# A change to a kernel

A Trainium2 kernel in Tile for eight cores. Each change is traced through the code before it is run; then its result is given, and at the end why.

## The inputs

From the reference program:

~~~python
D_MODEL = 2048
BATCH = 1
SEQ = 256
DEPTH = 1
CHUNK = 64
Q_BLOCK = 128
POOL_WINDOWS = (2, 4, 8, 16)
POOL_GROUPS = 4
POOL_WIDTH = D_MODEL // 2
POOL_GROUP_DIM = POOL_WIDTH // POOL_GROUPS
N_HEADS = 8
HEAD_DIM = D_MODEL // 32
V_DIM = 2 * HEAD_DIM
QK_WIDTH = N_HEADS * 2 * HEAD_DIM
ATTN_WIDTH = N_HEADS * V_DIM
N_BRANCHES = 2
IN_COLS = POOL_WIDTH + 2 * QK_WIDTH + ATTN_WIDTH + N_BRANCHES * D_MODEL
NUM_BUCKETS = 32
MAX_DISTANCE = 128
PEER_HEADS = 8
N_KEYS = 128
N_EXPERTS = N_KEYS * N_KEYS
PEER_KEY_DIM = 256
PEER_HALF = PEER_KEY_DIM // 2
PEER_TOPK = 16
PEER_TOKEN_BLOCK = 128
PLE_DIM = 256
ALPHA = (2 * DEPTH) ** 0.25
BETA = (8 * DEPTH) ** -0.25
LN_EPS = 1e-5
MASK_VALUE = -1e30
kernel_name = "hybrid_pool_diffattn_peer_deepnorm"
_drawn_inputs = setup_float32
def setup_float32(seed: int = 0) -> dict:
    key = jax.random.key(0)
    ks = jax.random.split(key, 32)
    f32 = jnp.float32
    nrm = lambda k, shape, s: jax.random.normal(k, shape, f32) * s
    L, D = DEPTH, D_MODEL
    return {
        "x": nrm(ks[0], (BATCH, SEQ, D), 1.0),
        "p": nrm(ks[1], (DEPTH, BATCH, SEQ, PLE_DIM), 1.0),
        "ln_in_g": 1.0 + nrm(ks[2], (D,), 0.02),
        "ln_in_b": nrm(ks[3], (D,), 0.02),
        "w_in": nrm(ks[4], (L, D, IN_COLS), D ** -0.5),
        "pool_grp_w": nrm(ks[5], (L, POOL_GROUPS, POOL_GROUP_DIM, POOL_GROUP_DIM), POOL_GROUP_DIM ** -0.5),
        "pool_scale": 1.0 + nrm(ks[6], (L, POOL_WIDTH), 0.1),
        "lambda_q1": nrm(ks[7], (L, HEAD_DIM), 0.1),
        "lambda_k1": nrm(ks[8], (L, HEAD_DIM), 0.1),
        "lambda_q2": nrm(ks[9], (L, HEAD_DIM), 0.1),
        "lambda_k2": nrm(ks[10], (L, HEAD_DIM), 0.1),
        "subln_g": 1.0 + nrm(ks[11], (L, V_DIM), 0.02),
        "w_branch_pool": nrm(ks[12], (L, POOL_WIDTH, D), POOL_WIDTH ** -0.5 * BETA),
        "w_branch_attn": nrm(ks[13], (L, ATTN_WIDTH, D), ATTN_WIDTH ** -0.5 * BETA),
        "gate_b": nrm(ks[14], (L, N_BRANCHES, D), 0.1),
        "w_out": nrm(ks[15], (L, D, D), D ** -0.5 * BETA),
        "ln1_g": 1.0 + nrm(ks[16], (L, D), 0.02),
        "ln1_b": nrm(ks[17], (L, D), 0.02),
        "peer_wq": nrm(ks[18], (L, D, PEER_HEADS * PEER_KEY_DIM), D ** -0.5),
        "peer_keys1": nrm(ks[19], (L, N_KEYS, PEER_HALF), PEER_HALF ** -0.5),
        "peer_keys2": nrm(ks[20], (L, N_KEYS, PEER_HALF), PEER_HALF ** -0.5),
        "peer_u": nrm(ks[21], (L, N_EXPERTS, D), D ** -0.5),
        "peer_v": nrm(ks[22], (L, N_EXPERTS, D), BETA),
        "ple_w": nrm(ks[23], (L, PLE_DIM, D), PLE_DIM ** -0.5 * BETA),
        "ple_gate_w": nrm(ks[24], (L, D, D), D ** -0.5),
        "ln2_g": 1.0 + nrm(ks[25], (L, D), 0.02),
        "ln2_b": nrm(ks[26], (L, D), 0.02),
        "rel_bias": nrm(ks[27], (NUM_BUCKETS, N_HEADS), 0.5),
    }
def setup_float32(seed=0):
    import zlib
    import numpy as np
    out = dict(_drawn_inputs(seed))
    spreads = {}
    factors = {'lambda_k1': 187.576,
     'lambda_q2': 5.488,
     'lambda_k2': 8.0,
     'subln_g': 4.167,
     'ln2_g': 20.352,
     'ln2_b': 21.593,
     'lambda_q1': 27.642}
    for name, (base, spread) in spreads.items():
        noise = np.random.default_rng([zlib.crc32(name.encode()), seed]).standard_normal(out[name].shape)
        drawn = base * np.exp(spread * noise) if base else spread * noise
        out[name] = __import__('jax').numpy.asarray(drawn.astype(out[name].dtype))
    for name, factor in factors.items():
        out[name] = (out[name] * factor).astype(out[name].dtype)
    return out
def setup_inputs():
    return {k: jnp.asarray(v).astype(jnp.bfloat16) for k, v in setup_float32(0).items()}
~~~

## The kernel

This version passes the check below.

~~~python
from collections import deque
import numpy as np
import concourse.bass as bass
from concourse import mybir
BF = mybir.dt.bfloat16
F32 = mybir.dt.float32
U32 = mybir.dt.uint32
OP = mybir.AluOpType
ACT = mybir.ActivationFunctionType
AX = mybir.AxisListType
ALPHA = 2.0 ** 0.25
DEPTH = 3
YP = ((0, 6), (6, 12), (12, 16))
FP = ((0, 6), (6, 10), (10, 14), (14, 16))
EPS = 1e-5
ALL8 = ("core_a", "core_b", "hbm")
BUCKET_STARTS = [0, 1, 2, 3, 4, 5, 6, 7, 8, 12, 16, 23, 32, 46, 64, 91]
WINDOWS = (2, 4, 8, 16)
def input_shard_spec():
    return {
        "w_branch_pool": (None, None, ALL8),
        "w_branch_attn": (None, None, ALL8),
        "gate_b": (None, None, ALL8),
        "w_out": (None, ALL8, None),
        "peer_wq": (None, None, ALL8),
        "peer_u": (None, ALL8, None),
        "peer_v": (None, ALL8, None),
        "ple_w": (None, None, ALL8),
        "ple_gate_w": (None, None, ALL8),
        "rel_bias": (None, ALL8),
    }
def _constants():
    import ml_dtypes
    bf = ml_dtypes.bfloat16
    ident = np.eye(128, dtype=np.float32)
    flip = ident[:, ::-1]
    iota = np.tile(np.arange(128, dtype=np.float32)[None, :], (128, 1))
    misc = np.concatenate([ident, flip, iota], axis=1).astype(bf)
    rel = np.arange(512) - 255
    n = np.abs(rel)
    bucket = np.searchsorted(np.array(BUCKET_STARTS), n, side="right") - 1 + 16 * (rel > 0)
    onehot = (np.arange(32)[:, None] == bucket[None, :]).astype(bf)
    t = np.arange(256)
    pool = np.zeros((8, 256, 256), np.float32)
    for c in range(8):
        w = WINDOWS[c // 2]
        cnt = np.minimum(t + 1, w).astype(np.float32)
        inside = (t[:, None] <= t[None, :]) & (t[:, None] > t[None, :] - w)
        pool[c] = inside / cnt[None, :] - np.eye(256)
    return misc, onehot, pool.astype(bf)
def kernel(tc, ins, outs):
    nc = tc.nc
    misc_np, onehot_np, pool_np = _constants()
    misc_d = nc.inline_tensor(misc_np, name="c_misc")
    onehot_d = nc.inline_tensor(onehot_np, name="c_onehot")
    pool_d = nc.inline_tensor(pool_np, name="c_pool")
    pid = nc.sync.partition_id()
    K = 1024
    with (
        tc.sbuf_pool(name="big", bufs=1) as big,
        tc.sbuf_pool(name="small", bufs=1) as small,
        tc.psum_pool(name="pacc", bufs=4) as pacc,
        tc.psum_pool(name="ptr", bufs=2) as ptr,
        tc.psum_pool(name="psm", bufs=2) as psm,
        tc.tile_pool(name="dram", bufs=1, space=bass.MemoryType.DRAM) as dram,
        tc.manual_schedule(),
    ):
        def at(kb, shape, dt, name):
            return big.tile(shape, dt, name=name, offset=int(kb * K))
        def acc():
            return pacc.tile([128, 512], F32, name="acc")
        def tr():
            return ptr.tile([128, 1024], BF, name="tr")
        def sm():
            return psm.tile([128, 512], F32, name="sm")
        queue = []
        def load(out, in_):
            d = nc.sync.dma_start(out=out, in_=in_)
            if len(queue) >= DEPTH:
                tc.add_manual_dep(
                    d.ins, queue[-DEPTH].ins.name,
                    mybir.DependencyInfo(mybir.DependencyClass.Sync, mybir.DependencyReason.DATA),
                    reason="bounded load queue",
                )
            queue.append(d)
        fillers = deque()
        def pump(ns):
            while fillers and ns > 0:
                cost, emit = fillers.popleft()
                emit()
                ns -= cost
        uT = at(0, [128, 16, 2048], BF, "uT")
        win = at(64, [128, 16, 1024], BF, "win")
        xt = at(96, [128, 2, 2048], BF, "xt")
        xh = at(104, [128, 2, 2048], BF, "xh")
        xnT = at(178, [128, 16, 256], BF, "xnT")
        mixg = at(128, [128, 8, 256], BF, "mixg")
        ypT = at(186, [128, 8, 256], BF, "ypT")
        yag = at(132, [128, 8, 256], BF, "yag")
        wbp = at(96, [128, 8, 256], BF, "wbp")
        wba = at(100, [128, 8, 256], BF, "wba")
        wout = at(104, [128, 2, 2048], BF, "wout")
        grpw = at(190, [128, 8, 256], BF, "grpw")
        ident = small.tile([128, 384], BF, name="ident")
        idt = ident[:, 0:128]
        flip = ident[:, 128:256]
        iota = ident[:, 256:384]
        Pm = at(120, [128, 2, 256], BF, "Pm")
        xs = ins["x"]
        for t in range(2):
            for hf in range(2):
                load(
                    xt[:, t, hf * 1024:(hf + 1) * 1024],
                    xs[0, t * 128:(t + 1) * 128, hf * 1024:(hf + 1) * 1024],
                )
        nc.scalar.dma_start(out=ident[:], in_=misc_d[:, :])
        rows_a = small.tile([32, 128], BF, name="rows_a")
        for i, nm in enumerate(("ln_in_g", "ln_in_b")):
            nc.scalar.dma_start(
                out=rows_a[16 * i:16 * i + 16, :], in_=ins[nm][:].flatten().rearrange("(c p) -> c p", p=128)
            )
        oh_b = at(199.25, [32, 512], BF, "oh_b")
        nc.scalar.dma_start(out=oh_b[:], in_=onehot_d[:, :])
        rb = small.tile([32, 1], BF, name="rb")
        nc.scalar.dma_start(out=rb[:], in_=ins["rel_bias"][:, :], allow_slow_non_contiguous=True)
        rows = at(198, [128, 128], BF, "rows")
        nc.gpsimd.memset(rows[:], 0.0)
        for i, nm in enumerate(("ln1_g", "ln1_b", "ln2_g", "ln2_b")):
            nc.scalar.dma_start(
                out=rows[32 + 16 * i:48 + 16 * i, :], in_=ins[nm][:].flatten().rearrange("(c p) -> c p", p=128)
            )
        nc.scalar.dma_start(
            out=rows[96:104, :], in_=ins["pool_scale"][0, :].flatten().rearrange("(c p) -> c p", p=128)
        )
        nc.scalar.dma_start(
            out=rows[104:108, :], in_=ins["gate_b"][0, :, :].rearrange("b (c p) -> (b c) p", p=128)
        )
        nc.scalar.dma_start(out=rows[108:109, :], in_=ins["subln_g"][0:1, :])
        lam_in = at(198.25, [128, 4, 64], BF, "lam_in")
        for i, nm in enumerate(("lambda_q1", "lambda_k1", "lambda_q2", "lambda_k2")):
            nc.scalar.dma_start(out=lam_in[:, i, :], in_=ins[nm][0, :].flatten().partition_broadcast(128))
        w3 = ins["w_in"][0, :, :].rearrange("(c p) n -> p c n", p=128)
        for c0 in range(0, 16, 8):
            for dst, src in ((256, 1024), (384, 2048), (128, 3072), (0, 0)):
                load(win[:, c0:c0 + 8, dst:dst + 128], w3[:, c0:c0 + 8, bass.ds(pid * 128 + src, 128)])
        pid_a = nc.scalar.partition_id()
        nc.scalar.dma_start(
            out=Pm[:], in_=pool_d[bass.ds(pid_a, 1), :, :].rearrange("o (t p) n -> p (o t) n", p=128)
        )
        nc.scalar.preload_act_table(ACT.Exp)
        eps_c = small.tile([128, 1], F32, name="eps_c")
        nc.gpsimd.memset(eps_c[:], EPS)
        mhalf = small.tile([128, 1], F32, name="mhalf")
        nc.gpsimd.memset(mhalf[:], -0.5)
        ones_f = small.tile([128, 128], F32, name="ones_f")
        nc.gpsimd.memset(ones_f[:], 1.0 / 2048.0)
        cols_ap = tr()
        nc.tensor.transpose(cols_ap[:, 0:32], rows_a[:], idt[0:32, 0:32])
        cols_a = small.tile([128, 32], F32, name="cols_a")
        nc.vector.tensor_copy(cols_a[:], cols_ap[:, 0:32])
        g_in, b_in = cols_a[:, 0:16], cols_a[:, 16:32]
        def rsqrt(out, in_, eps, n):
            nc.gpsimd.tensor_scalar(in_, in_, eps, None, OP.add)
            nc.gpsimd.tensor_tensor(out, in_, mhalf[0:n, :], OP.pow)
        st = [at(201.75 + t / 8, [128, 4, 6], F32, f"st{t}") for t in range(2)]
        mv = small.tile([128, 2, 2], F32, name="mv")
        rstd = small.tile([128, 2], F32, name="rstd")
        warm = sm()
        for j in range(10):
            nc.tensor.matmul(warm[:, :], xt[:, 0, 0:128], xt[:, 0, 0:512], start=True, stop=True)
        for t in range(2):
            for j in range(4):
                nc.vector.bn_stats(st[t][:, j, :], xt[:, t, j * 512:(j + 1) * 512])
            nc.vector.bn_aggr(mv[:, t, :], st[t][:])
            rsqrt(rstd[:, t:t + 1], mv[:, t, 1:2], EPS, 128)
        for t in range(2):
            nc.vector.tensor_scalar(
                xh[:, t, :], xt[:, t, :], mv[:, t, 0:1], rstd[:, t:t + 1], OP.subtract, OP.mult
            )
        for c2 in range(4):
            tp = tr()
            for c in range(4):
                for t in range(2):
                    nc.tensor.transpose(
                        tp[:, c * 256 + t * 128:c * 256 + t * 128 + 128],
                        xh[:, t, (c2 * 4 + c) * 128:(c2 * 4 + c + 1) * 128],
                        idt,
                    )
            for c in range(4):
                k = c2 * 4 + c
                if c % 2 == 0:
                    nc.vector.tensor_scalar(
                        xnT[:, k, :], tp[:, c * 256:(c + 1) * 256], g_in[:, k:k + 1], b_in[:, k:k + 1], OP.mult, OP.add
                    )
                else:
                    nc.scalar.activation(
                        xnT[:, k, :], tp[:, c * 256:(c + 1) * 256], ACT.Identity,
                        bias=b_in[:, k:k + 1], scale=g_in[:, k:k + 1],
                    )
        bv_p = sm()
        nc.tensor.matmul(bv_p[0:1, :], rb[:], oh_b[:], start=True, stop=True)
        bv = at(200.25, [1, 512], BF, "bv")
        nc.scalar.copy(bv[:], bv_p[0:1, :])
        bv_d = dram.tile([512], BF, name="bv_d")
        nc.scalar.dma_start(out=bv_d[:].unsqueeze(0), in_=bv[:])
        biasH = at(121, [128, 2, 256], BF, "biasH")
        for t in range(2):
            src = bv_d[:]
            hank = bass.AP(tensor=src.tensor, offset=src.offset + 128 - 128 * t, ap=[[1, 128], [1, 256 if t else 128]])
            nc.scalar.dma_start(out=biasH[:, t, 0:(256 if t else 128)], in_=hank)
        for dst, src in ((512, 4096), (768, 6144)):
            for c0 in range(0, 16, 8):
                load(win[:, c0:c0 + 8, dst:dst + 256], w3[:, c0:c0 + 8, bass.ds(pid * 256 + src, 256)])
        xo = at(186, [32, 2048], BF, "xo")
        load(xo[:], xs[0, bass.ds(pid * 32, 32), :])
        sto = small.tile([32, 4, 6], F32, name="sto")
        agb = small.tile([128, 32], F32, name="agb")
        u3 = ins["peer_u"][0].rearrange("(e p) d -> e p d", p=128)
        uraw = {}
        def load_u(e, kb):
            uraw[e] = at(kb, [128, 2048], BF, f"ur{e}")
            load(uraw[e][:], u3[e])
        halves = []
        def flip_u(e):
            for h in range(2):
                box = {}
                def one(k, h=h, box=box):
                    if k == 0:
                        box["tp"] = tr()
                    tp = box["tp"]
                    nc.tensor.transpose(
                        tp[:, k * 128:(k + 1) * 128], uraw[e][:, (h * 8 + k) * 128:(h * 8 + k + 1) * 128], idt
                    )
                    if k == 7:
                        dst = uT[:, h * 8:h * 8 + 8, e * 128:(e + 1) * 128]
                        src = tp[:].rearrange("p (k e) -> p k e", k=8)
                        if len(halves) % 5 in (0, 2, 4):
                            nc.vector.tensor_copy(dst, src)
                        else:
                            nc.scalar.copy(dst, src)
                        halves.append(e)
                for k in range(8):
                    fillers.append((66, lambda k=k, one=one: one(k)))
        load(grpw[:], ins["pool_grp_w"][0].rearrange("g (k p) n -> p (g k) n", p=128))
        load(wbp[:], ins["w_branch_pool"][0].rearrange("(c p) n -> p c n", p=128))
        load(wba[:], ins["w_branch_attn"][0].rearrange("(c p) n -> p c n", p=128))
        wo3 = ins["w_out"][0].rearrange("(c p) n -> p c n", p=128)
        wout_loaded = []
        gt = at(126, [128, 4, 256], BF, "gt")
        gates_done = []
        def gate(j):
            box = {}
            def one(k):
                if k == 0:
                    box["p"] = acc()
                g_p = box["p"]
                nc.tensor.matmul(
                    g_p[:, 0:256], win[:, k, 512 + j * 128:640 + j * 128], xnT[:, k, :], start=k == 0, stop=k == 15
                )
                if k == 15:
                    gates_done.append(j)
                    nc.scalar.activation(gt[:, j, :], g_p[:, 0:256], ACT.Tanh, bias=hgb[:, j:j + 1], scale=0.5)
            for k in range(16):
                fillers.append((131, lambda k=k: one(k)))
        env = {}
        def small_setup():
            cols_p = tr()
            nc.tensor.transpose(cols_p[:, 0:128], rows[:], idt)
            cols = small.tile([128, 128], F32, name="cols")
            nc.vector.tensor_copy(cols[:], cols_p[:, 0:128])
            g1, b1 = cols[:, 32:48], cols[:, 48:64]
            g2 = cols[:, 64:80]
            hgb = small.tile([128, 4], F32, name="hgb")
            nc.vector.tensor_scalar(hgb[:], cols[:, 104:108], 0.5, None, OP.mult)
            subg = small.tile([128, 1], F32, name="subg")
            nc.vector.tensor_scalar(subg[:], cols[:, 108:109], 0.8 * 128.0 ** 0.5, None, OP.mult)
            lprod = at(198.75, [128, 2, 64], F32, "lprod")
            for i in range(2):
                nc.vector.tensor_tensor(lprod[:, i, :], lam_in[:, 2 * i, :], lam_in[:, 2 * i + 1, :], OP.mult)
            lsum = small.tile([128, 2], F32, name="lsum")
            nc.vector.reduce_sum(lsum[:], lprod[:], AX.X)
            lexp = small.tile([128, 2], F32, name="lexp")
            nc.scalar.activation(lexp[:], lsum[:], ACT.Exp)
            nlam = small.tile([128, 1], F32, name="nlam")
            nc.vector.scalar_tensor_tensor(
                nlam[:], lexp[:, 1:2], -0.2, lexp[:, 0:1], OP.add, OP.subtract
            )
            nc.vector.memset(biasH[64:128, 0, 64:128], -1e30)
            nc.vector.memset(biasH[64:128, 1, 192:256], -1e30)
            env.update(cols=cols, g1=g1, b1=b1, g2=g2, hgb=hgb, subg=subg, nlam=nlam)
        a_xv = [acc() for _ in range(2)]
        a_qk = [acc() for _ in range(2)]
        for k in range(16):
            if k == 8:
                small_setup()
            for t in range(2):
                nc.tensor.matmul(
                    a_xv[t][:, 0:256], xnT[:, k, t * 128:(t + 1) * 128], win[:, k, 0:256],
                    start=k == 0, stop=k == 15,
                )
            for j in range(2):
                nc.tensor.matmul(
                    a_qk[j][:, 0:256], win[:, k, 256 + 128 * j:384 + 128 * j], xnT[:, k, :],
                    start=k == 0, stop=k == 15,
                )
        cols, g1, b1, g2, hgb, subg, nlam = (
            env[n] for n in ("cols", "g1", "b1", "g2", "hgb", "subg", "nlam")
        )
        xv = at(122, [128, 2, 256], BF, "xv")
        qkT = at(123, [128, 2, 256], BF, "qkT")
        nc.vector.tensor_scalar(qkT[:, 0, :], a_qk[0][:, 0:256], 0.125, None, OP.mult)
        nc.scalar.copy(qkT[:, 1, :], a_qk[1][:, 0:256])
        nc.vector.tensor_copy(xv[:, 0, :], a_xv[0][:, 0:256])
        nc.scalar.copy(xv[:, 1, :], a_xv[1][:, 0:256])
        yaT = at(124.5, [128, 256], BF, "yaT")
        ys = [at(194 + b / 2, [128, 8, e - b, 32], BF, f"ys{b}") for b, e in YP]
        yr = [at(136 + b / 2, [128, 8, e - b, 32], BF, f"yr{b}") for b, e in YP]
        x1g = [at(144 + 4 * i, [128, 8, 8, 32], BF, f"x1g{i}") for i in range(2)]
        x1s = at(123, [128, 16, 32], BF, "x1s")
        def x1(k):
            return x1g[k // 8][:, :, k % 8, :]
        sk = at(131, [16, 8, 96], BF, "sk")
        rk = at(177, [128, 96], BF, "rk")
        er = at(176, [128, 8, 64], BF, "er")
        Gs = at(186, [128, 8, 16, 32], BF, "Gs")
        Gr = at(152, [128, 8, 16, 32], BF, "Gr")
        fs = [at(186 + b / 2, [128, 8, e - b, 32], BF, f"fs{b}") for b, e in FP]
        fr = [at(160 + b / 2, [128, 8, e - b, 32], BF, f"fr{b}") for b, e in FP]
        zo = at(132, [128, 512], BF, "zo")
        og = [at(168 + 4 * i, [128, 8, 256], BF, f"og{i}") for i in range(2)]
        shared = [mixg, yag, *yr, *x1g, rk, er, Gr, *fr, *og]
        with tc.collective(
            replica_groups=[list(range(8))], shared_outs=[s[:] for s in shared], sems=len(shared)
        ) as cc:
            sems = iter(cc.sems)
            def send(out, in_, **kw):
                s = next(sems)
                inc = cc.remote_dma_broadcast_einops(out[:], in_, remote_sem=s, **kw)
                cc.wait_inc(s, inc, acquire=[out[:]])
            nmx = small.tile([128, 2, 2], F32, name="nmx")
            zs = small.tile([128, 2, 2], F32, name="zs")
            prs = [at(196 + 2 * t, [128, 2, 256], F32, f"pr{t}") for t in range(2)]
            aa = at(194, [128, 2, 256], BF, "aa")
            aT = at(125, [128, 2, 256], BF, "aT")
            load(wout[:], wo3)
            load_u(0, 112)
            load_u(1, 116)
            for j in range(4):
                gate(j)
            fillers.append((1, lambda: [load_u(e, 64 + 4 * (e - 4)) for e in range(4, 12)]))
            for e in range(2):
                flip_u(e)
            fillers.append((0, lambda: load_u(2, 112)))
            fillers.append((0, lambda: load_u(3, 116)))
            scs = []
            for t in range(2):
                km = 128 * (t + 1)
                sc = [acc(), acc()]
                scs.append(sc)
                for a in range(2):
                    nc.tensor.matmul(
                        sc[a][:, 0:km], flip, biasH[:, t, 0:km], start=True, stop=False
                    )
                    nc.tensor.matmul(
                        sc[a][:, 0:km], qkT[64 * a:64 * a + 64, 0, t * 128:(t + 1) * 128],
                        qkT[64 * a:64 * a + 64, 1, 0:km], start=False, stop=True,
                    )
            mix = at(124, [128, 256], BF, "mix")
            mx_p = sm()
            for t in range(2):
                nc.tensor.matmul(mx_p[:, 0:256], xv[:, t, 0:128], Pm[:, t, :], start=t == 0, stop=t == 1)
            nc.scalar.copy(mix[:], mx_p[:, 0:256])
            send(mixg, mix[:], repeat="R p f -> S p R f")
            aT_p = sm()[:].bitcast(BF)
            kms = (128, 256)
            for t in range(2):
                mx = small.tile([128, 2], F32, name=f"mx{t}")
                for a in range(2):
                    nc.vector.reduce_max(mx[:, a:a + 1], scs[t][a][:, 0:kms[t]], AX.X)
                nc.vector.tensor_scalar(nmx[:, t, :], mx[:], -1.0, None, OP.mult)
                for a in range(2):
                    nc.scalar.activation(
                        prs[t][:, a, 0:kms[t]], scs[t][a][:, 0:kms[t]], ACT.Exp, bias=nmx[:, t, a:a + 1],
                        accum_out=zs[:, t, a:a + 1],
                    )
            for t in range(2):
                km, pr = kms[t], prs[t]
                rz = small.tile([128, 2], F32, name=f"rz{t}")
                nc.vector.reciprocal(rz[:], zs[:, t, :])
                rl = small.tile([128, 1], F32, name=f"rl{t}")
                nc.vector.tensor_tensor(rl[:], rz[:, 1:2], nlam[:], OP.mult)
                nc.vector.tensor_scalar(pr[:, 1, 0:km], pr[:, 1, 0:km], rl[:], None, OP.mult)
                nc.vector.scalar_tensor_tensor(
                    aa[:, t, 0:km], pr[:, 0, 0:km], rz[:, 0:1], pr[:, 1, 0:km], OP.mult, OP.add
                )
                pump(2100 if t == 0 else 500)
                for kt in range(t + 1):
                    nc.tensor.transpose(
                        aT_p[:, kt * 256 + t * 128:kt * 256 + t * 128 + 128], aa[:, t, kt * 128:(kt + 1) * 128], idt
                    )
                nc.vector.tensor_copy(
                    aT[:, 0:t + 1, t * 128:(t + 1) * 128],
                    aT_p[:, 0:512].rearrange("p (k q) -> p k q", k=2)[:, 0:t + 1, t * 128:(t + 1) * 128],
                )
            yT_p = sm()[:].bitcast(BF)
            yns = []
            for t in range(2):
                if t == 1:
                    pump(400)
                o_p = acc()
                for kt in range(t + 1):
                    nc.tensor.matmul(
                        o_p[:, 0:128], aT[:, kt, t * 128:(t + 1) * 128], xv[:, kt, 128:256],
                        start=kt == 0, stop=kt == t,
                    )
                sq = at(195.5, [128, 128], F32, "sq")
                ms = small.tile([128, 1], F32, name=f"ms{t}")
                nc.scalar.activation(sq[:], o_p[:, 0:128], ACT.Square, accum_out=ms[:])
                ra = small.tile([128, 1], F32, name=f"ra{t}")
                rsqrt(ra[:], ms[:], 128.0 * EPS, 128)
                yn = at(195 + t * 0.25, [128, 128], BF, f"yn{t}")
                yns.append((yn, o_p, ra))
            for t in range(2):
                yn, o_p, ra = yns[t]
                nc.vector.tensor_scalar(yn[:], o_p[:, 0:128], ra[:], None, OP.mult)
            pump(1300)
            for t in range(2):
                nc.tensor.transpose(yT_p[:, t * 128:(t + 1) * 128], yns[t][0][:], idt)
            nc.vector.tensor_scalar(yaT[:], yT_p[:, 0:256], subg[:], None, OP.mult)
            send(yag, yaT[:], repeat="R p f -> S p R f")
            for j in range(4):
                nc.vector.bn_stats(sto[:, j, :], xo[:, j * 512:(j + 1) * 512])
            nc.vector.tensor_scalar(agb[:], cols_a[:], ALPHA, None, OP.mult)
            so = small.tile([32, 4], F32, name="so")
            nc.vector.bn_aggr(so[:, 0:2], sto[:])
            rsqrt(so[:, 1:2], so[:, 1:2], EPS, 32)
            dgo = at(201, [32, 2, 32], F32, "dgo")
            for i in range(2):
                nc.vector.tensor_scalar(dgo[:, i, :], ident[0:32, 0:32], so[:, i:i + 1], 2048.0, OP.mult, OP.mult)
            xo_p = tr()
            for k in range(16):
                nc.tensor.transpose(xo_p[:, k * 32:(k + 1) * 32], xo[:, k * 128:(k + 1) * 128], ident[0:32, 0:32])
            while len(gates_done) < 4:
                pump(1)
            pump(1)
            for j2 in range(4):
                yp_p = acc()
                for o in range(2):
                    j = 2 * j2 + o
                    for kk in range(2):
                        nc.tensor.matmul(
                            yp_p[:, o * 256:(o + 1) * 256], grpw[:, 2 * j2 + kk, o * 128:(o + 1) * 128],
                            mixg[:, 2 * j2 + kk, :], start=kk == 0, stop=kk == 1,
                        )
                for o in range(2):
                    j = 2 * j2 + o
                    if o:
                        nc.scalar.activation(
                            ypT[:, j, :], yp_p[:, o * 256:(o + 1) * 256], ACT.Copy, scale=cols[:, 96 + j:97 + j]
                        )
                    else:
                        nc.vector.tensor_scalar(
                            ypT[:, j, :], yp_p[:, o * 256:(o + 1) * 256], cols[:, 96 + j:97 + j], None, OP.mult
                        )
            nc.scalar.preload_act_table(ACT.Sqrt)
            for e in range(2, 12):
                flip_u(e)
            m0 = at(120, [128, 2, 256], F32, "m0")
            m1 = at(196, [128, 2, 256], F32, "m1")
            mb = at(122, [128, 2, 256], BF, "mb")
            bp_p = acc()
            for o in range(2):
                for k in range(8):
                    nc.tensor.matmul(
                        bp_p[:, o * 256:(o + 1) * 256], wbp[:, k, o * 128:(o + 1) * 128], ypT[:, k, :],
                        start=k == 0, stop=k == 7,
                    )
            for o in range(2):
                nc.vector.scalar_tensor_tensor(
                    m0[:, o, :], gt[:, o, :], 1.0, bp_p[:, o * 256:(o + 1) * 256], OP.add, OP.mult
                )
            xno = at(202, [128, 16, 32], F32, "xno")
            bc_p = sm()
            nc.tensor.matmul(
                bc_p[:, 0:64], ones_f[0:32, :], dgo[:].rearrange("p a b -> p (a b)"), start=True, stop=True
            )
            bco = at(201.25, [128, 2, 32], F32, "bco")
            nc.vector.tensor_copy(bco[:].rearrange("p a b -> p (a b)"), bc_p[:, 0:64])
            def b16(ap):
                return ap.unsqueeze(1).to_broadcast([128, 16, 32])
            def c32(ap):
                return ap.unsqueeze(2).to_broadcast([128, 16, 32])
            nc.vector.tensor_tensor(
                xno[:], xo_p[:, 0:512].rearrange("p (k t) -> p k t", k=16), b16(bco[:, 0, :]), OP.subtract
            )
            nc.vector.tensor_tensor(xno[:], xno[:], b16(bco[:, 1, :]), OP.mult)
            nc.vector.tensor_tensor(xno[:], xno[:], c32(agb[:, 0:16]), OP.mult)
            nc.vector.tensor_tensor(xno[:], xno[:], c32(agb[:, 16:32]), OP.add)
            pump(300)
            ba_ps = [acc(), acc()]
            for o in range(2):
                ba_p = ba_ps[o]
                for k in range(8):
                    nc.tensor.matmul(
                        ba_p[:, 0:256], wba[:, k, o * 128:(o + 1) * 128], yag[:, k, :],
                        start=k == 0, stop=k == 7,
                    )
                nc.vector.scalar_tensor_tensor(
                    m1[:, o, :], gt[:, 2 + o, :], 1.0, ba_p[:, 0:256], OP.add, OP.mult
                )
                nc.vector.tensor_tensor(mb[:, o, :], m0[:, o, :], m1[:, o, :], OP.add)
            pump(1000)
            x1own = at(96, [128, 16, 32], F32, "x1own")
            pstA = at(124, [128, 16, 2, 32], F32, "pst")
            for p4, (b, e) in enumerate(YP):
                for h2 in range((e - b) // 2):
                    y_p = acc()
                    for o in range(2):
                        k = b + h2 * 2 + o
                        for kk in range(2):
                            nc.tensor.matmul(
                                y_p[:, o * 256:(o + 1) * 256], wout[:, kk, k * 128:(k + 1) * 128], mb[:, kk, :],
                                start=kk == 0, stop=kk == 1,
                            )
                    dst = ys[p4][:, :, 2 * h2:2 * h2 + 2, :].rearrange("p s k t -> p k s t")
                    src = y_p[:].rearrange("p (k s t) -> p k s t", k=2, s=8)
                    if h2 % 2 == 0:
                        nc.scalar.activation(dst, src, ACT.Copy, scale=0.5)
                    else:
                        nc.vector.tensor_scalar(dst, src, 0.5, None, OP.mult)
                send(yr[p4], ys[p4][:], rearrange="R p S k t -> S p R k t")
            def norm(nm, recv, pieces, res, pst, kb, gaps):
                t_p = sm()
                done = []
                for piece, (b, e), gap in zip(recv, pieces, gaps):
                    n = e - b
                    pump(gap)
                    s_p = sm()
                    for r in range(8):
                        nc.tensor.matmul(
                            s_p[:, 0:32 * n], idt, piece[:, r, :, :].rearrange("p k t -> p (k t)"),
                            start=r == 0, stop=r == 7,
                        )
                    nc.vector.tensor_tensor(
                        pst[:, b:e, 0, :], s_p[:, 0:32 * n].rearrange("p (k t) -> p k t", k=n), res[:, b:e, :], OP.add
                    )
                    nc.scalar.activation(pst[:, b:e, 1, :], pst[:, b:e, 0, :], ACT.Square)
                    if e == 16:
                        pump(500)
                    done.extend(range(b, e))
                    for k in done if e == 16 else ():
                        nc.tensor.matmul(
                            t_p[:, 0:64], ones_f[:], pst[:, k, :, :].rearrange("p a t -> p (a t)"),
                            start=k == 0, stop=k == 15,
                        )
                mur = at(kb, [128, 2, 32], F32, f"mur{nm}")
                nc.vector.tensor_copy(mur[:, 0, :], t_p[:, 0:32])
                m2 = at(kb + 0.25, [128, 32], F32, f"m2{nm}")
                nc.vector.tensor_tensor(m2[:], mur[:, 0, :], mur[:, 0, :], OP.mult)
                nc.vector.scalar_tensor_tensor(m2[:], t_p[:, 32:64], EPS, m2[:], OP.add, OP.subtract)
                nc.scalar.activation(m2[:], m2[:], ACT.Sqrt)
                nc.vector.reciprocal(mur[:, 1, :], m2[:])
                return mur
            def bk(ap, n=8):
                return ap.unsqueeze(1).to_broadcast([128, n, 32])
            mur = norm("a", yr, YP, xno, pstA, 195.5, (1500, 500, 1500))
            xc = at(120, [128, 16, 32], F32, "xc")
            for i in range(2):
                h = slice(8 * i, 8 * i + 8)
                nc.vector.tensor_tensor(xc[:, h, :], pstA[:, h, 0, :], bk(mur[:, 0, :]), OP.subtract)
                nc.vector.tensor_tensor(xc[:, h, :], xc[:, h, :], bk(mur[:, 1, :]), OP.mult)
                nc.vector.tensor_tensor(
                    xc[:, h, :], xc[:, h, :], g1[:, h].unsqueeze(2).to_broadcast([128, 8, 32]), OP.mult
                )
                nc.vector.tensor_tensor(
                    x1s[:, h, :], xc[:, h, :], b1[:, h].unsqueeze(2).to_broadcast([128, 8, 32]), OP.add
                )
                send(x1g[i], x1s[:, h, :], repeat="R p k t -> S p R k t")
            nc.vector.tensor_tensor(x1own[:], xc[:], b1.unsqueeze(2).to_broadcast([128, 16, 32]), OP.add)
            base = at(141, [128, 16, 32], F32, "base")
            nc.vector.tensor_scalar(base[:], x1own[:], ALPHA, None, OP.mult)
            nc.scalar.preload_act_table(ACT.Exp)
            wq = at(186, [128, 16, 256], BF, "wq")
            load(wq[:], ins["peer_wq"][0].rearrange("(c p) n -> p c n", p=128))
            load_u(12, 112)
            load_u(13, 116)
            for e in (12, 13):
                flip_u(e)
            plg = at(178, [128, 16, 256], BF, "plg")
            load(plg[:], ins["ple_gate_w"][0].rearrange("(c p) n -> p c n", p=128))
            plw = at(202, [128, 2, 256], BF, "plw")
            load(plw[:], ins["ple_w"][0].rearrange("(c p) n -> p c n", p=128))
            pn = at(123, [128, 2, 256], BF, "pn")
            load(pn[:], ins["p"][0, 0].rearrange("(t p) n -> p t n", p=128))
            kn = at(124, [128, 2, 128], BF, "kn")
            load(kn[:, 0, :], ins["peer_keys1"][0])
            load(kn[:, 1, :], ins["peer_keys2"][0])
            kT = at(177.25, [128, 2, 128], BF, "kT")
            pT = at(203, [128, 2, 256], BF, "pT")
            pump(7000)
            load_u(14, 64)
            load_u(15, 68)
            for e in (14, 15):
                flip_u(e)
            tp = tr()
            for i in range(2):
                nc.tensor.transpose(tp[:, i * 128:(i + 1) * 128], kn[:, i, :], idt)
                for t in range(2):
                    nc.tensor.transpose(
                        tp[:, 256 + i * 256 + t * 128:384 + i * 256 + t * 128], pn[:, t, i * 128:(i + 1) * 128], idt
                    )
            nc.vector.tensor_copy(kT[:].rearrange("p a b -> p (a b)"), tp[:, 0:256])
            nc.vector.tensor_copy(pT[:].rearrange("p a b -> p (a b)"), tp[:, 256:768])
            hg = at(194, [128, 16, 256], BF, "hg")
            hbox = {}
            def expert(e):
                while halves.count(e) < 2:
                    pump(1)
                if e % 2 == 0:
                    hbox["p"] = acc()
                h_p = hbox["p"]
                o = e % 2
                for k in range(16):
                    nc.tensor.matmul(
                        h_p[:, o * 256:(o + 1) * 256], uT[:, k, e * 128:(e + 1) * 128], x1(k),
                        start=k == 0, stop=k == 15,
                    )
                if o:
                    nc.scalar.activation(
                        hg[:, e - 1:e + 1, :].rearrange("p a b -> p (a b)"), h_p[:], ACT.Gelu
                    )
            vv = [None] * 16
            v3 = ins["peer_v"][0].rearrange("(e p) d -> e p d", p=128)
            def load_v(*order):
                for e in order:
                    ve_ = at(64 + 4 * e, [128, 2048], BF, f"v{e}")
                    load(ve_[:], v3[e])
                    vv[e] = ve_
            qT = at(143, [128, 2, 256], BF, "qT")
            qL = at(135, [128, 2, 256], BF, "qL")
            for i in range(2):
                q_p = acc()
                for k in range(16):
                    nc.tensor.matmul(
                        q_p[:, 0:256], wq[:, k, i * 128:(i + 1) * 128], x1(k),
                        start=k == 0, stop=k == 15,
                    )
                nc.scalar.copy(qT[:, i, :], q_p[:, 0:256])
                nc.vector.tensor_tensor(qL[:, i, :], q_p[:, 0:256], qT[:, i, :], OP.subtract)
            load_v(8, 9, 2, 3, 4, 5, 6, 7, 12, 13, 14, 15)
            expert(0)
            pks = []
            for t in range(2):
                s_p = sm()
                for i in range(2):
                    for qq in (qT, qL):
                        nc.tensor.matmul(
                            s_p[:, i * 128:(i + 1) * 128], qq[:, i, t * 128:(t + 1) * 128], kT[:, i, :],
                            start=qq is qT, stop=qq is qL,
                        )
                s = at(128 + 4 * t, [128, 2, 128], F32, f"s_sb{t}")
                nc.scalar.copy(s[:].rearrange("p a b -> p (a b)"), s_p[:, 0:256])
                v16 = at(133 + (0 + 832 * t) / K, [128, 2, 16], F32, f"v16{t}")
                i16 = at(133 + (128 + 832 * t) / K, [128, 2, 16], U32, f"i16{t}")
                for i in range(2):
                    nc.vector.max(v16[:, i, 0:8], s[:, i, :])
                    nc.vector.max_index(i16[:, i, 0:8], v16[:, i, 0:8], s[:, i, :])
                    nc.vector.match_replace(s[:, i, :], v16[:, i, 0:8], s[:, i, :], -3e38)
                    nc.vector.max(v16[:, i, 8:16], s[:, i, :])
                    nc.vector.max_index(i16[:, i, 8:16], v16[:, i, 8:16], s[:, i, :])
                cand = at(129, [128, 16, 16], F32, "cand")
                nc.vector.tensor_tensor(
                    cand[:], v16[:, 0, :].unsqueeze(2).to_broadcast([128, 16, 16]),
                    v16[:, 1, :].unsqueeze(1).to_broadcast([128, 16, 16]), OP.add,
                )
                cf = cand[:].rearrange("p a b -> p (a b)")
                cv = at(133 + (256 + 832 * t) / K, [128, 16], F32, f"cv{t}")
                ci = at(133 + (320 + 832 * t) / K, [128, 16], U32, f"ci{t}")
                nc.vector.max(cv[:, 0:8], cf)
                nc.vector.max_index(ci[:, 0:8], cv[:, 0:8], cf)
                nc.vector.match_replace(cf, cv[:, 0:8], cf, -3e38)
                nc.vector.max(cv[:, 8:16], cf)
                nc.vector.max_index(ci[:, 8:16], cv[:, 8:16], cf)
                ncm = small.tile([128, 1], F32, name=f"ncm{t}")
                nc.vector.tensor_scalar(ncm[:], cv[:, 0:1], -1.0, None, OP.mult)
                ex = at(133 + (384 + 832 * t) / K, [128, 16], F32, f"ex{t}")
                z = small.tile([128, 1], F32, name=f"z{t}")
                nc.scalar.activation(ex[:], cv[:], ACT.Exp, bias=ncm[:], accum_out=z[:])
                rzz = small.tile([128, 1], F32, name=f"rzz{t}")
                nc.vector.reciprocal(rzz[:], z[:])
                pk = at(133 + (448 + 832 * t) / K, [128, 3, 16], BF, f"pk{t}")
                nc.vector.tensor_scalar(pk[:, 2, :], ex[:], rzz[:], None, OP.mult)
                ab = at(133 + (576 + 832 * t) / K, [128, 2, 16], U32, f"ab{t}")
                nc.vector.tensor_scalar(ab[:, 0, :], ci[:], 4, None, OP.logical_shift_right)
                nc.vector.tensor_scalar(ab[:, 1, :], ci[:], 15, None, OP.bitwise_and)
                abf = at(133 + (704 + 832 * t) / K, [128, 2, 16], BF, f"abf{t}")
                nc.vector.tensor_copy(abf[:], ab[:])
                i16f = at(133 + (768 + 832 * t) / K, [128, 2, 16], BF, f"i16f{t}")
                nc.vector.tensor_copy(i16f[:], i16[:])
                for i in range(2):
                    eq = at(130, [128, 16, 16], BF, "eq")
                    nc.vector.tensor_tensor(
                        eq[:], abf[:, i, :].unsqueeze(2).to_broadcast([128, 16, 16]),
                        iota[:, 0:16].unsqueeze(1).to_broadcast([128, 16, 16]), OP.is_equal,
                    )
                    nc.vector.tensor_tensor(
                        eq[:], eq[:], i16f[:, i, :].unsqueeze(1).to_broadcast([128, 16, 16]), OP.mult
                    )
                    with nc.allow_low_precision("exact small integers"):
                        nc.vector.reduce_sum(pk[:, i, :], eq[:], AX.X)
                pks.append(pk)
            for e in range(1, 5):
                expert(e)
            while fillers:
                pump(1)
            tpk = tr()
            for t in range(2):
                for i in range(3):
                    nc.tensor.transpose(
                        tpk[0:16, i * 256 + t * 128:i * 256 + t * 128 + 128], pks[t][:, i, :], idt
                    )
            for i in range(3):
                nc.vector.tensor_copy(
                    sk[:, :, i * 32:(i + 1) * 32],
                    tpk[0:16, i * 256:(i + 1) * 256].rearrange("p (s t) -> p s t", s=8),
                )
            send(rk, sk[:], rearrange="R j S f -> S (R j) f")
            oh1 = at(128, [128, 32, 128], BF, "oh1")
            oh2 = at(104, [128, 32, 128], BF, "oh2")
            rkf = at(143, [128, 96], F32, "rkf")
            nc.vector.tensor_copy(rkf[:], rk[:])
            for t in range(32):
                nc.vector.tensor_scalar(
                    oh1[:, t, :], iota, rkf[:, t:t + 1], rkf[:, 64 + t:65 + t], OP.is_equal, OP.mult
                )
                nc.vector.tensor_scalar(oh2[:, t, :], iota, rkf[:, 32 + t:33 + t], None, OP.is_equal)
            load_v(0, 1)
            for e in range(5, 10):
                expert(e)
            for t4 in range(8):
                if t4 % 2:
                    expert(10 + t4 // 2)
                gp = sm()
                for j in range(4):
                    t = t4 * 4 + j
                    nc.tensor.matmul(
                        gp[:, j * 128:(j + 1) * 128], oh2[:, t, :], oh1[:, t, :], start=True, stop=True
                    )
                dst = Gs[:].rearrange("p s i t -> p (s i) t")[:, :, t4 * 4:t4 * 4 + 4]
                src = gp[:].rearrange("p (t e) -> p e t", t=4)
                if t4 % 2 == 0:
                    nc.scalar.copy(dst, src)
                else:
                    nc.vector.tensor_copy(dst, src)
            send(Gr, Gs[:], rearrange="R p S i t -> S p R i t")
            load_v(10, 11)
            for e in range(14, 16):
                expert(e)
            es = at(135, [128, 8, 64], BF, "es")
            for i in range(2):
                e_p = acc()
                for k in range(16):
                    nc.tensor.matmul(
                        e_p[:, 0:256], plg[:, k, i * 128:(i + 1) * 128], x1(k),
                        start=k == 0, stop=k == 15,
                    )
                for kk in range(2):
                    nc.tensor.matmul(
                        e_p[:, 256:512], plw[:, kk, i * 128:(i + 1) * 128], pT[:, kk, :],
                        start=kk == 0, stop=kk == 1,
                    )
                th = at(143, [128, 256], F32, "th")
                nc.scalar.activation(th[:], e_p[:, 0:256], ACT.Tanh, scale=0.5)
                nc.vector.tensor_scalar(th[:], th[:], 0.5, 0.5, OP.mult, OP.add)
                nc.vector.tensor_tensor(
                    es[:, :, i * 32:(i + 1) * 32], th[:].rearrange("p (s t) -> p s t", s=8),
                    e_p[:, 256:512].rearrange("p (s t) -> p s t", s=8), OP.mult,
                )
            send(er, es[:], rearrange="R p S f -> S p R f")
            basef = base[:].rearrange("p k t -> p (k t)")
            nc.vector.tensor_tensor(basef, basef, er[:].rearrange("p r f -> p (r f)"), OP.add)
            dg = at(136, [128, 16, 128], BF, "dg")
            for k in range(16):
                nc.vector.tensor_scalar(dg[:, k, :], idt, g2[:, k:k + 1], None, OP.mult)
            bq = at(140, [128, 512], BF, "bq")
            for q in range(4):
                nc.sync.dma_start(
                    out=bq[32 * q:32 * q + 32, :], in_=ins["ln2_b"][:].flatten()[q * 512:(q + 1) * 512].partition_broadcast(32)
                )
            for e in range(16):
                hv = hg[:, e, :].rearrange("p (r t) -> p r t", r=8)
                nc.vector.tensor_tensor(hv, hv, Gr[:, :, e, :], OP.mult)
            for p4, (b, e_) in enumerate(FP):
                for h2 in range((e_ - b) // 2):
                    f_p = acc()
                    for o in range(2):
                        k = b + h2 * 2 + o
                        for e in range(16):
                            nc.tensor.matmul(
                                f_p[:, o * 256:(o + 1) * 256], vv[e][:, k * 128:(k + 1) * 128], hg[:, e, :],
                                start=e == 0, stop=e == 15,
                            )
                    dst = fs[p4][:, :, 2 * h2:2 * h2 + 2, :].rearrange("p s k t -> p k s t")
                    src = f_p[:].rearrange("p (k s t) -> p k s t", k=2, s=8)
                    if p4 == 3:
                        nc.scalar.copy(dst[:, 0:1], src[:, 0:1])
                        nc.vector.tensor_copy(dst[:, 1:2], src[:, 1:2])
                    elif h2 % 2 == 0:
                        nc.scalar.copy(dst, src)
                    else:
                        nc.vector.tensor_copy(dst, src)
                send(fr[p4], fs[p4][:], rearrange="R p S k t -> S p R k t")
            nc.scalar.preload_act_table(ACT.Sqrt)
            pstB = at(128, [128, 16, 2, 32], F32, "pstB")
            mur = norm("b", fr, FP, base, pstB, 143.5, (0, 0, 0, 0))
            zf = at(133, [128, 4, 4, 32], BF, "zf")
            zt = at(134, [128, 4, 4, 32], F32, "zt")
            pz = pstB[:, :, 0, :].rearrange("p (q m) t -> p q m t", q=4)
            for h in range(2):
                hm = slice(2 * h, 2 * h + 2)
                for x, (o, i0, op, j) in enumerate(((zt, pz, OP.subtract, 0), (zf, zt, OP.mult, 1))):
                    nc.vector.tensor_tensor(
                        o[:, :, hm, :], i0[:, :, hm, :] if x else pz[:, :, hm, :],
                        mur[:, j, :].unsqueeze(1).unsqueeze(1).to_broadcast([128, 4, 2, 32]), op,
                    )
                o_p = acc()
                for q in range(4):
                    for m in range(2):
                        nc.tensor.matmul(
                            o_p[32 * q:32 * q + 32, m * 128:(m + 1) * 128], zf[:, q, 2 * h + m, :],
                            dg[:, 4 * q + 2 * h + m, :], start=True, stop=True, tile_position=(0, 32 * q),
                        )
                hc = slice(256 * h, 256 * h + 256)
                nc.vector.tensor_tensor(zo[:, hc], o_p[:, 0:256], bq[:, hc], OP.add)
                send(og[h], zo[:, hc], repeat="R p f -> S p R f")
                for q in range(4):
                    (nc.sync if q % 2 else nc.scalar).dma_start(
                        out=outs[0][0, :, q * 512 + 256 * h:q * 512 + 256 * h + 256].rearrange("(r t) f -> t r f", r=8),
                        in_=og[h][32 * q:32 * q + 32, :, :],
                    )
~~~

## The check

Each version is built for the chip and then run in the instruction-level simulator with its race detector on. The run must end, and the outputs must be finite and agree with the reference within bounds. A version can fail by a data race, a semaphore race, a deadlock, NaN or inf, wrong values, a read of memory that it has not written, or a refusal by the build. The simulator fills memory that was never written with NaN and refuses most reads of bytes that still belong to an earlier tile. Tile gives a tile its slot at its first write; tiles of one tag take their slots in the order in which the code first writes them, while other ready work may be reordered; a deadlock over slots is found when the kernel is built. The race detector takes semaphore waits and drains, with what follows from them, as order. Queue order serves between TensorE's matmuls and transposes, except in the row-tile case below; on another engine it does not order a compute instruction's write after an earlier compute instruction's read, whatever the distance. It also counts as data races, when nothing orders them, two engines on one PSUM bank and 32-partition quadrant, reads included; two matmuls from different row tiles of one tiling mode into one bank and quadrant; and two Pool instructions in which different Q7 cores both read or both write the same 16 partitions, the cores being counted from each operand's start partition. A wait on an engine's compute instruction covers its earlier compute instructions. Most reads of SBUF or PSUM bytes last written under another tensor's name are refused, padding included.

## Change 1, to the kernel above

~~~diff
--- before.py
+++ after.py
@@ -10,6 +10,7 @@
 AX = mybir.AxisListType
 ALPHA = 2.0 ** 0.25
 DEPTH = 3
+EO = (0, 1, 4, 5, 6, 7, 8, 9, 10, 11, 2, 3, 12, 13, 14, 15)
 YP = ((0, 6), (6, 12), (12, 16))
 FP = ((0, 6), (6, 10), (10, 14), (14, 16))
 EPS = 1e-5
@@ -463,7 +464,7 @@
                             ypT[:, j, :], yp_p[:, o * 256:(o + 1) * 256], cols[:, 96 + j:97 + j], None, OP.mult
                         )
             nc.scalar.preload_act_table(ACT.Sqrt)
-            for e in range(2, 12):
+            for e in (4, 5, 6, 7, 8, 9, 10, 11, 2, 3):
                 flip_u(e)
             m0 = at(120, [128, 2, 256], F32, "m0")
             m1 = at(196, [128, 2, 256], F32, "m1")
@@ -613,7 +614,8 @@
             nc.vector.tensor_copy(pT[:].rearrange("p a b -> p (a b)"), tp[:, 256:768])
             hg = at(194, [128, 16, 256], BF, "hg")
             hbox = {}
-            def expert(e):
+            def expert(i):
+                e = EO[i]
                 while halves.count(e) < 2:
                     pump(1)
                 if e % 2 == 0:
~~~

### Trace

1. Hunks.
- `EO` is new: a host tuple of sixteen expert numbers. It touches no buffer.
- The flip loop becomes 4..11, then 2, 3. It touches the `fillers` order, tag `tr`, `uT` columns, and the reads of `ur2`..`ur11` (112, 116 and 64..96 KiB).
- `expert(i)` now uses `e = EO[i]`. It touches the order of `acc` tiles, `uT` reads and `hg` writes.

2. Is `EO` a permutation that keeps pairs adjacent? It reads 0,1 | 4,5 | 6,7 | 8,9 | 10,11 | 2,3 | 12,13 | 14,15. Each pair is even then odd, so `if e % 2 == 0: hbox["p"] = acc()` opens the bank and the odd one writes `hg[:, e - 1:e + 1, :]`. Calls cover i = 0; 1..4; 5..9; 10..13 at odd `t4`; 14, 15. All sixteen are written once. Splitting a pair around other work (4 then 5) leaves `hbox["p"]` set. This closes.

3. Does each flip still write its own `uT` columns? `uT[:, h*8:h*8+8, e*128:(e+1)*128]` depends only on e. The copy engine follows `len(halves) % 5`, which follows position; both engines only copy, so values do not change.

4. How far do the pumps go? Before the flip loop, fillers hold 64 gate items of 131 ns, one load item, 32 items of 66 ns for flips 0 and 1, then the zero-cost loads of `ur2` and `ur3`. The early pumps take 17, 4, 4 and 10 gate items. `while len(gates_done) < 4` finishes all 64, and the following `pump(1)` emits the `ur4`..`ur11` loads. Next come 160 items from the changed loop.

5. Flip items by pump, at 66 ns each: pump(300) 5; pump(1000) 16 (total 21); norm "a" pumps 1500 → 23 (44), 500 → 8 (52), 1500 → 23 (75), and the extra 500 → 8 (83). Less the 32 of flips 0 and 1, 51 items of the loop are emitted. Before the change that was all of 2 and 3 plus 19 items. After it, it is all of 4, 5 and 6 plus three items of 7; no item of 2 or 3.

6. Then `load_u(12, 112)` and `load_u(13, 116)` are emitted directly, onto the bytes of `ur2` and `ur3`, whose transposes are not yet emitted. Is that a read of another tile's bytes? The passing code offers a comparison: it loads `v12` at 112 while flips of 12 are still in `fillers`, since 83 + 107 = 190 items of 256 are out by then. So a later tile's first write evidently waits for all accessors of the earlier tile, including those written further on. The question becomes whether those waits can be met.

7. `pump(7000)`: 106 × 66 = 6996, so 107 items go out; 51 + 107 = 158 of 160. The two missing are k = 6 and k = 7 of the second half of the last e. Formerly this was e = 11, at 92 KiB, whose next owner is `v7`, needed only late. Now it is e = 3, at 116 KiB, whose next owner is `ur13`.

8. Sync queue order: `wq`, `ur12`, `ur13`, `plg`, `plw`, `pn`, `kn`. `ur12` waits for the transposes of `ur2`, which lie inside pump(7000) on TensorE and need nothing later; it proceeds. `ur13` waits for all transposes of `ur3`, including k = 6 and 7.

9. Where does TensorE issue those two? After pump(7000) come `nc.tensor.transpose(tp[...], kn[:, i, :], idt)` and the `pn` transposes, then q, then `expert(0)` (its halves are complete, so no pump). The pair 6, 7 is emitted only in `expert(1)`..`expert(4)` if halves are lacking (they map to 1, 4, 5, 6, all flipped) or in `while fillers: pump(1)`. So both come after the `kn` transposes.

10. The cycle: `kn` transposes on TensorE wait for the `kn` load; that load sits on the sync queue behind `ur13`; `ur13` waits for `ur3`'s last two transposes; these sit on TensorE behind the `kn` transposes. The Trainium skill says matmuls start and complete in program order, and that a DMA's semaphore wait is taken on the issuing sequencer, so neither queue steps past. `tc.manual_schedule()` shows no freedom to reorder.

11. Other places: `load_u(14, 64)` and `load_u(15, 68)` follow finished flips 4 and 5, better than before. `v7` at 92 meets complete flips of 11.

12. Weighing: the cycle holds on every schedule that keeps code order. If instead the load did not wait, the later transposes would read bytes written as `ur12`/`ur13`; step 6 makes that less likely. The forecast is a deadlock, found over the 116 KiB slot.

Verdict before the run: it deadlocks (chance of passing: 4 in 100).

### Result

The version deadlocked.

~~~text
concourse.bass_interp.DeadlockException: Deadlock detected!
Tile ur13_931 (needed by I-932, InstDMACopy from kernel.py::79) is waiting for a slot of tag 'offset=118784 bytes=4096 bufs=1 align_bytes=32' of pool 'big' (bufs=1); all of that tag's slots are held by ur3_788.
If the tiles on a line above must be live at the same time, raise bufs= for their tag or give some of them another tag.
If tiles on the same bytes must be live at the same time, give one of them other bytes, for example with offset= or a larger ring window.
Core 0, ins I-934, InstDMACopy from kernel.py::79 deadlocked waiting for instruction I-932, InstDMACopy from kernel.py::79 to start in instruction I-934
Core 0, ins I-936, InstDMACopy from kernel.py::79 deadlocked waiting for instruction I-934, InstDMACopy from kernel.py::79 to start in instruction I-936
Core 0, ins I-1078, InstDMACopy from kernel.py::79 deadlocked waiting for instruction I-941, InstDMACopy from kernels/tile_own_b7020
~~~

## Trying a fix

Steps 7 to 10 found it: 118784 is 116 KiB, `ur13_931` is loaded by I-932, and `ur3_788` holds the slot. I-934 and I-936 queue behind; the I-1078 line is cut. The last two `ur3` transposes must precede the `kn` transposes, keeping the order.

~~~diff
--- before.py
+++ after.py
@@ -600,4 +600,6 @@
             pT = at(203, [128, 2, 256], BF, "pT")
             pump(7000)
+            while halves.count(3) < 2:
+                pump(1)
             load_u(14, 64)
             load_u(15, 68)
~~~

The added loop emits exactly two items, 158 becoming 160, so `ur3` is fully read before TensorE meets `kn`, and `ur13` can start. No tile is added, and the last half's `tr` tile is copied out before `tp` is taken. `ur14` and `ur15` follow finished flips of 4 and 5; later flips stay ahead of their experts. The remaining risk is a slot or bank wait hidden by this deadlock, or a miscount elsewhere, which looks small. Chance of passing: 93 in 100.

The patched version passed the check.

The run confirms that two more items before `tp = tr()` end the deadlock; it was not run on a chip. The patch cures the fault for the check and keeps both new orders, giving up only the deferral of those two transposes. "must precede" is too strong: by the code, loading `kn` and `pn` ahead of `load_u(13, 116)` would also break the cycle, which no run tested.

## Why change 1 failed

A slot is freed only after its old tile's last reader. That reader closes a cycle when it stands on an in-order queue behind work that needs a load queued after the waiting one. The rule comes from the message, the code and the patched run. Before the change the same two-item shortfall fell on expert 11, whose slot passes to `v7`; nothing issued before expert 11's last transposes needed that load or one queued after it.

On a chip. The build stops while the instructions are being ordered, so no program exists and nothing reaches a chip.

The trace in hindsight. The forecast was right. Steps 7 to 10 decided it, and they hold. The order of `EO` and the reuse of slots 64 to 92 hold too: the patched version keeps both and passes.

Step 6 rested on an inference, drawn from the `v12` load, that a later tile waits for readers emitted after it. The message settles this for `ur13`, and so closes step 12's alternative of a load that did not wait. Step 10's TensorE leg is not in the printed part of the message. The patched version bears it out: the added loop only places the two missing transposes ahead of the `kn` transposes, and the deadlock is gone.

To carry over. When work handed out by a timed filler queue is reordered, recount which items remain unemitted at each fixed load that reuses a slot, and check that the old tile's last reader is not placed behind work that needs that load or one queued after it.
